# Hybrid attention block with top-k indexing, gating and output projection

A Trainium2 kernel in raw Bass, and a series of changes to it. Each change is traced through the code, then its result is given.

The kernel projects normalised tokens through streamed weight tiles, runs indexed and relative-bias attention heads, gates them, and projects the output. Each fp32 weight tile lands in one of RING = 4 slots; the scalar engine writes its f32r high part to hi_slots and the vector engine writes the residue to lo_slots. The tensor engine works through the 16 entries of STARTS, plain tiles into acc banks 0 and 1, and broad tiles, which carry the narrow index columns, into acc banks 2 and 3 and aux[0] and aux[1]. A ones_mat matmul into aux[2] sums the squares from which the scalar and vector engines make rstd. All order between engines comes from explicit semaphores: hi_done, lo_done and mm_done for the tiles, acc_out and aux_read for the reuse of PSUM.

## The inputs

The reference program's inputs, by name, type and shape:

~~~text
x: float32 [1, 256, 2048]
norm_gain: float32 [1, 2048]
w_in: float32 [1, 2048, 9296]
rel_bias: float32 [1, 8, 257]
w_out: float32 [1, 2048, 2048]
final_gain: float32 [2048]
~~~

## The kernel

This version passes the check below. Parts that the changes do not touch are left out, as marked.

~~~python
import concourse.bass as bass
from concourse import mybir
from contextlib import ExitStack
P = 128
D = 2048
T = 256
TM = T // P
KT = D // P
CB = 512
HD = 128
HEADS = 8
CHUNK = 64
MAX_REL = 128
IDX_H, IDX_D = 16, 64
TOP = 64
EPS = 1e-6
NARROW = IDX_D + IDX_H
WIDE = CB + NARROW
WIDE_STEP = 640
PART = CB // 2
REST = WIDE - PART
V_REST = CB - PART
QT = T - CHUNK
assert TOP == CHUNK
QK_SCALE = HD ** -0.5
IDX_SCALE = IDX_H ** -0.5 * IDX_D ** -0.5
BIG = 1e30
MASKED = -1e30
NOT_ADMITTED = -1e38
TAKEN = -3e38
G_TOKENS = 4
G_WIDE, G_QI, G_INDEX, G_VB, G_VA, G_QKA, G_GATE, G_OUT, G_END = 1, 2, 3, 8, 9, 10, 14, 18, 22
ROW_VB, VA_FIRST, ROW_VA = 6, 8, 9
UK = 2
UNITS = KT // UK
RING = 4
PAIRED = 4
HALVED = 2
PLAIN, BROAD = 0, 1
STARTS = ([(kind, u) for u in range(PAIRED) for kind in (PLAIN, BROAD)] +
          [(kind, u) for kind in (PLAIN, BROAD) for u in range(PAIRED, UNITS)])
PLAIN_END = STARTS.index((PLAIN, UNITS - 1)) + 1
SQUARES = {PLAIN_END - 4: (0, 1), PLAIN_END - 3: (2, 3), PLAIN_END - 2: (4, 5), PLAIN_END - 1: (6,), PLAIN_END: (7,)}
def hybrid_block(nc, xT, x, norm_gain, w_blocks, w_narrow, rel_bias, wo_blocks, final_gain, out):
# ... lines 45 to 47 left out
    ALU = mybir.AluOpType
    ACT = mybir.ActivationFunctionType
    AX = mybir.AxisListType
    ds = bass.ds
    with ExitStack() as ctx:
        def sb(name, shape, dt=f32):
            return ctx.enter_context(nc.sbuf_tensor(name, shape, dt))
        def pb(name, shape):
            return ctx.enter_context(nc.psum_tensor(name, shape, f32))
        def sem(name):
            return ctx.enter_context(nc.semaphore(name))
        raw_slots = sb("raw_slots", [P, RING, UK * WIDE])
        slots = sb("slots", [P, 2, RING, UK * WIDE_STEP], f32r)
        hi_slots, lo_slots = slots[:, 0, :, :], slots[:, 1, :, :]
        w_raw = raw_slots[:, :, 0:UK * CB]
        w_hi = hi_slots[:, :, 0:UK * CB].rearrange("p r (k c) -> p r k c", k=UK)
        w_lo = lo_slots[:, :, 0:UK * CB].rearrange("p r (k c) -> p r k c", k=UK)
        parts_hi = sb("parts_hi", [P, 4 * T + 2 * P], f32r)
        parts_lo = sb("parts_lo", [P, 4 * T + 2 * P], f32r)
        acts = sb("acts", [P, KT, 2, T], f32r)
        a_hi, a_lo = acts[:, :, 0, :], acts[:, :, 1, :]
        v0_hi = sb("v0_hi", [P, 4, CB], f32r)
        v0_lo = sb("v0_lo", [P, 4, CB], f32r)
# ... lines 71 to 165 left out
        raw_max = sem("raw_max")
        q_staged = sem("q_staged")
        qk_rest = sem("qk_rest")
        khi_done = sem("khi_done")
        klo_done = sem("klo_done")
        qhi_done = sem("qhi_done")
        qnow_ready = sem("qnow_ready")
        qi_doubled = sem("qi_doubled")
        kboth_done = sem("kboth_done")
        half_moved = sem("half_moved")
        halves_added = sem("halves_added")
        iscored = sem("iscored")
        iscored0 = sem("iscored0")
        isum_done = sem("isum_done")
        isum_step = sem("isum_step")
        isum0_done = sem("isum0_done")
        isum0_step = sem("isum0_step")
        i_moved = sem("i_moved")
        i_joined = sem("i_joined")
        top_step = sem("top_step")
# ... lines 186 to 218 left out
        ext_dram = nc.dram_tensor("ext_dram", (HEADS, 3 * P), f32, kind="Internal").ap()
        AUX0_INDEX, AUX0_PAIRS = 1, 9
        AUX1_INDEX, AUX1_PAIRS = 1, 5
        N_LATE, N_GATE, N_END = 4, 8, 12
        AUX3_PAIRS = 1
        HALF = CHUNK
        def flat(t):
            return t.rearrange("p a b -> p (a b)")
        v0_hi_flat, v0_lo_flat, v1_flat = (flat(t[:, :, :]) for t in (v0_hi, v0_lo, v1))
        o_flat = o[:, :, :, :].rearrange("p b m c -> p (b m c)")
        x_square = o_flat.rearrange("p (u c) -> p u c", u=UNITS)
        x_sum = x_square[:, 0, :]
        v_half = x_square[:, 3, :].rearrange("p (m c) -> p m c", m=TM)
        bias_back = o_flat[:, D:2 * D].rearrange("p (h k) -> p h k", h=HEADS)
        w_hi4 = hi_slots[:, :, 0:UK * CB].rearrange("p r (k c) -> p r k c", k=2 * UK)
        w_lo4 = lo_slots[:, :, 0:UK * CB].rearrange("p r (k c) -> p r k c", k=2 * UK)
        raw_wide = raw_slots[:, :, :].rearrange("p r (k c) -> p r k c", k=UK)
        hi_wide, lo_wide = (t[:, :, :].rearrange("p r (k c) -> p r k c", k=UK) for t in (hi_slots, lo_slots))
        nhi_flat, nlo_flat = parts_hi[:, :], parts_lo[:, :]
        ki_hi, ki_both = nhi_flat[:, 0:2 * T], nhi_flat[:, 4 * T:5 * T]
        qi_twice = (nhi_flat[:, 2 * T:2 * T + 2 * QT], nlo_flat[:, 0:2 * QT])
        qi_lo = nlo_flat[:, 2 * T:2 * T + 2 * QT]
# ... lines 241 to 244 left out
        WORDS = 2 * (P + T)
        planes = flat(qiT[:, :, :]).bitcast(u16)[:, 0:2 * WORDS].rearrange("p (s n) -> p s n", s=2)
        planes_T = flat(qiT[:, :, :]).bitcast(u16)[:, 2 * WORDS:4 * WORDS].rearrange("p (s n) -> p s n", s=2)
        def halves(words):
            return flat(words[:, :, :]).bitcast(u16).rearrange("p (n s) -> p s n", s=2)
        PROJ_WORDS = 4 * T
# ... lines 251 to 257 left out
        def proj_home(n):
            if n >= N_GATE:
                return halves(z).rearrange("p s (c n) -> p s c n", c=2)
            first, step = ((0, 2), (4, 2), (1, 2), (5, 2), (0, 1), (2, 1), (4, 1), (6, 1))[n]
            return qk[:, :, :].bitcast(u16).rearrange("p c (n s) -> p s c n", s=2)[:, :, first:first + step + 1:step, :]
        def feature_use(g, half):
            return 2 * (g - G_QI) + half
        def narrow_loads(p):
            return sum(kind == BROAD and q % RING == p % RING for q, (kind, _) in enumerate(STARTS[:p + 1]))
        def token_count(g):
            return g - (G_OUT - 5)
        VECTOR_PARTS = ((0, slice(0, D // 2)), (0, slice(D // 2, D)), (1, slice(0, CB)), (1, slice(CB, 2 * CB)),
                        (1, slice(2 * CB, 1408)))
        SCALAR_PART = slice(1408, D)
        V_COLUMNS = (slice(0, PART), slice(PART, CB))
# ... lines 273 to 275 left out
            def load(u, src):
                sp.dma_start(w_raw[:, u % RING, :], src).then_inc(w_landed[u % RING], 16)
            def load_features(u, rows):
                half, j = u // 4, u % 4
                c = (j % 2) * CB + half * T
                sp.dma_start(w_raw[:, u % RING, :].rearrange("p (q c) -> p q c", q=4),
                             rows[:, 4 * (j // 2):4 * (j // 2) + 4, c:c + T]).then_inc(w_landed[u % RING], 16)
            def load_narrow(p, u):
                sp.dma_start(raw_wide[:, p % RING, :, CB:WIDE],
                             w_narrow[:, u * UK * NARROW:(u + 1) * UK * NARROW].rearrange("p (k c) -> p k c", k=UK)
                             ).then_inc(nw_landed[p % RING], 16)
            def load_xT(u):
                k = slice(UK * u, UK * u + UK)
                sp.dma_start(xT_land[:, k, :], xT[:, k, :]).then_inc(xT_landed[u], 16)
# ... lines 290 to 313 left out
            def turn_planes(pair):
                sp.wait_ge(planes_made, pair + 1)
                sp.dma_start_transpose(flat(planes_T).rearrange("p (t q) -> p t q", q=P),
                                       flat(planes)).then_inc(planes_turned, 16)
            def feature_block(g, row):
                for u in range(UNITS):
                    sp.wait_ge(lo_done, g * UNITS + (u - RING + 1))
                    load_features(u, w_blocks[ds(row, 1), :, :, :].rearrange("o u p c -> p (o u) c"))
# ... lines 322 to 329 left out
            def turn_projection(n):
                sp.wait_ge(proj_split, n + 1)
                source, turned = proj_planes(n)
                sp.dma_start_transpose(flat(turned).rearrange("p (t q) -> p t q", q=P),
                                       flat(source)).then_inc(proj_turned, 16)
# ... lines 335 to 343 left out
            def out_unit(g, u):
                sp.wait_ge(lo_done, g * UNITS + (u - RING + 1))
                load(u, wo_blocks[ds(g - G_OUT, 1), u, :, :].rearrange("o p c -> (o p) c"))
# ... lines 347 to 360 left out
        def _(pool):
            pool.dma_start(gain[:, :], norm_gain).then_inc(gain_landed, 16)
            nc.gpsimd.memset(ident[:, :], 0.0).then_inc(cleared, 1)
            nc.gpsimd.memset(ones[:, :], 1.0).then_inc(cleared, 1)
            nc.gpsimd.memset(ones_mat[:, :], 1.0).then_inc(cleared, 1)
            for h in range(HEADS):
                nc.gpsimd.memset(neg_slope[:, h:h + 1], -(2.0 ** (-8.0 * (h + 1) / HEADS))).then_inc(cleared, 1)
            pool.wait_ge(cleared, 3 + HEADS)
            nc.gpsimd.affine_select(out=ident[:, :], in_=ident[:, :], compare_op=ALU.not_equal, fill=1.0,
                                    base=0, pattern=[[-1, P]], channel_multiplier=1).then_inc(patterned, 1)
            nc.gpsimd.iota(dist[:, :], pattern=[[-1, T]], base=P, channel_multiplier=1,
                           allow_small_or_imprecise_dtypes=True).then_inc(patterned, 1)
            pool.wait_ge(xT_landed[UNITS - 1], 16)
            pool.dma_start(bias_ext[:, 0:2 * MAX_REL + 1], rel_bias).then_inc(row_landed, 16)
# ... lines 375 to 389 left out
            pool.wait_ge(ext_stored, 16)
            pool.wait_ge(summed, UNITS)
            windows = bass.AP(tensor=ext_dram.tensor, offset=ext_dram.offset + 1,
                              ap=[[1, P], [3 * P, HEADS], [1, T]])
# ... lines 394 to 398 left out
            def split_projection(n):
                pool.wait_ge(proj_out, n + 1)
                nc.gpsimd.tensor_copy(proj_planes(n)[0], halves(z)).then_inc(proj_split, 1)
                pool.wait_ge(proj_split, n + 1)
            pool.wait_ge(qnow_ready, 8)
            def join_late(n):
                pool.wait_ge(proj_turned, 16 * n + 16)
                nc.gpsimd.tensor_copy(proj_home(n), proj_planes(n)[1].rearrange("p s (c n) -> p s c n", c=2)
                                      ).then_inc(proj_joined, 1)
                pool.wait_ge(proj_joined, n + 1)
            x_rows = x_flat.rearrange("p (m d) -> p m d", m=TM)
            for n in range(N_LATE, N_END):
                split_projection(n)
                join_late(n)
                if n == N_END - 2:
                    pool.wait_ge(scored, HEADS)
                    pool.dma_start(x_rows[:, :, 0:CB], x[:, :, 0:CB]).then_inc(res_landed, 16)
            pool.dma_start(x_rows[:, :, CB:D], x[:, :, CB:D]).then_inc(rest_landed, 16)
        @block.tensor
        def _(pe):
            def mm3(dst, k, m, hi, lo, start, stop):
                t = slice(m * P, m * P + P)
                nc.tensor.matmul(dst, a_hi[:, k, t], hi, start=start, stop=False)
                nc.tensor.matmul(dst, a_hi[:, k, t], lo, start=False, stop=False)
                return nc.tensor.matmul(dst, a_lo[:, k, t], hi, start=False, stop=stop)
# ... lines 424 to 432 left out
            def both_out(count):
                pe.wait_ge(acc_out[0], count)
                pe.wait_ge(acc_out[1], count)
            def feature_unit(g, u, start_token=0):
                half, j = u // 4, u % 4
                n = T - start_token
                tokens = slice(start_token, T)
                pair = half
                pe.wait_ge(lo_done, g * UNITS + (u + 1))
                for q in range(2 * UK):
                    k = 2 * (4 * (j // 2) + q) + j % 2
                    for f in range(2):
                        bank = (2 * pair + f) * CB
                        whole = acc[:, bank:bank + 2 * n].rearrange("p (x t) -> p x t", x=2)
                        nc.tensor.matmul(whole, w_hi4[:, u % RING, q, f * HD:f * HD + HD], acts[:, k, :, tokens],
                                         start=(k == 0), stop=False)
                    for f in range(2):
                        bank = (2 * pair + f) * CB
                        last = nc.tensor.matmul(acc[:, bank:bank + n], w_lo4[:, u % RING, q, f * HD:f * HD + HD],
                                                a_hi[:, k, tokens], start=False, stop=(k == KT - 1))
                last.then_inc(mm_done, 1)
# ... lines 454 to 458 left out
            for m in range(TM):
                nc.tensor.matmul(acc[:, m * CB:m * CB + CB - HD // 2], ki_bd[:, 0, 0:P], zeros,
                                 start=True, stop=True)
            def plain_pass(p, k, a, w, start=False, stop=False):
                c = slice((k % UK) * CB, (k % UK) * CB + CB)
                for m in range(TM):
                    last = nc.tensor.matmul(acc[:, m * CB:m * CB + CB], a[:, k, m * P:m * P + P], w[:, p % RING, c],
                                            start=start, stop=stop)
                return last
            def broad_pass(p, k, a, w, start=False, at=0):
                c = (k % UK) * WIDE_STEP
                for m in range(TM):
                    t = slice(m * P, m * P + P)
                    bank = (TM + m) * CB + at
                    nc.tensor.matmul(acc[:, bank:bank + PART], a[:, k, t],
                                     w[:, p % RING, c:c + PART], start=start, stop=False)
                    last = nc.tensor.matmul(aux[m][:, 0:REST], a[:, k, t], w[:, p % RING, c + PART:c + WIDE],
                                            start=start, stop=False)
                return last
            def broad_tile(p, k):
                c = (k % UK) * WIDE_STEP
                stop = k == KT - 1
                for m in range(TM):
                    t = slice(m * P, m * P + P)
                    bank = acc[:, (TM + m) * CB:(TM + m) * CB + CB]
                    both = slots[:, :, p % RING, c:c + PART]
                    rest = [s[:, p % RING, c + PART:c + WIDE] for s in (hi_slots, lo_slots)]
                    nc.tensor.matmul(aux[m][:, 0:REST], a_hi[:, k, t], rest[0], start=False, stop=False)
                    nc.tensor.matmul(aux[m][:, 0:REST], a_hi[:, k, t], rest[1], start=False, stop=False)
                    nc.tensor.matmul(aux[m][:, 0:REST], a_lo[:, k, t], rest[0], start=False, stop=stop)
                    nc.tensor.matmul(bank[:, 0:PART], a_lo[:, k, t], hi_slots[:, p % RING, c:c + PART],
                                     start=False, stop=False)
                    last = nc.tensor.matmul(bank.rearrange("p (s c) -> p s c", s=2), a_hi[:, k, t], both,
                                            start=False, stop=stop)
                return last
            for u in range(HALVED):
                for kk in range(UK):
                    k = u * UK + kk
                    for p, a_pass in ((2 * u, plain_pass), (2 * u + 1, broad_pass)):
                        if k == 0:
                            pe.wait_ge(a0_done, 1)
                        else:
                            pe.wait_ge(ahi_done, k)
                        pe.wait_ge((half_hi, hi_done)[kk], p + 1)
                        a_pass(p, k, a_hi, hi_slots, start=(k == 0))
                        pe.wait_ge(alo_done, k + 1)
                        a_pass(p, k, a_lo, hi_slots)
                        pe.wait_ge((half_lo, lo_done)[kk], p + 1)
                        if a_pass == broad_pass:
                            last = a_pass(p, k, a_hi, lo_slots, at=PART)
                        else:
                            last = a_pass(p, k, a_hi, lo_slots)
                        if kk == UK - 1:
                            last.then_inc(mm_done, 1)
            for p, (kind, u) in enumerate(STARTS):
                if p >= 2 * HALVED:
                    pe.wait_ge(alo_done, UK * u + UK)
                    pe.wait_ge(lo_done, p + 1)
                    for k in range(UK * u, UK * u + UK):
                        if kind == PLAIN:
                            plain_pass(p, k, a_hi, hi_slots)
                            plain_pass(p, k, a_hi, lo_slots)
                            last = plain_pass(p, k, a_lo, hi_slots, stop=(k == KT - 1))
                        else:
                            last = broad_tile(p, k)
                    last.then_inc(mm_done, 1)
                if p == PLAIN_END:
                    pe.wait_ge(cleared, 3 + HEADS)
                    pe.wait_ge(summed, UNITS)
                    nc.tensor.matmul(aux[2][:, 0:T], ones_mat[:, :], x_sum[:, 0:T], start=True,
                                     stop=True).then_inc(ssq_made, 1)
            both_out(1)
            for u in range(UNITS):
                if u == 4:
                    both_out(2)
                feature_unit(G_QI, u, CHUNK)
                if u == 5:
                    pe.wait_ge(patterned, 1)
                    pe.wait_ge(aux_read[1], 1)
                    for m in range(TM):
                        last = nc.tensor.transpose(aux[0][:, m * P:m * P + P], ki_nat[:, m, :], ident[:, :])
                    last.then_inc(kit_done, 1)
            def index_late(i, c):
                pe.wait_ge(klo_done, 1)
                pe.wait_ge(kboth_done, 1)
                pe.wait_ge(qnow_ready, 2 * i + 2)
                pe.wait_ge(qi_doubled, 32 * i + 32)
                pe.wait_ge(aux_read[0], 2 * i + (AUX0_INDEX + c))
                t1 = slice(P + c * P, P + c * P + P)
                nc.tensor.matmul(aux[0][:, :], qi_lo[:, t1], ki_hi, start=True, stop=False)
                for h in range(2):
                    last = nc.tensor.matmul(aux[0][:, h * T:h * T + T], qi_twice[h][:, t1], ki_both,
                                            start=False, stop=(h == 1))
                last.then_inc(iscored, 1)
            def index_early(i):
                pe.wait_ge(aux_read[1], i + AUX1_INDEX)
                early = [t[:, 0:P] for t in (qi_lo, *qi_twice)]
                nc.tensor.matmul(aux[1][:, 0:2 * P], early[0], ki_hi.rearrange("p (h t) -> p h t", h=2)[:, :, 0:P],
# ... lines 557 to 591 left out
            def score_pair(pair, k_chunk):
                pe.wait_ge(q_staged, pair + 1)
                pe.wait_ge(aux_read[0], pair + AUX0_PAIRS)
                pe.wait_ge(aux_read[1], AUX1_PAIRS)
                if pair > 0:
                    pe.wait_ge(biased, pair)
# ... lines 598 to 600 left out
                    nc.tensor.matmul(late, q_hi[:, h, :], k_hi[:, h, :], start=True, stop=False)
                    nc.tensor.matmul(late, q_hi[:, h, :], k_lo[:, h, :], start=False, stop=False)
                    nc.tensor.matmul(late, q_lo[:, h, :], k_hi[:, h, :], start=False, stop=True)
                for h in range(2):
                    last = nc.tensor.matmul(aux[1][:, h * P:h * P + P], q_early[:, h, :],
                                            flat(qk[:, ds(k_chunk, 1), h * T:h * T + P]), start=True, stop=True)
                last.then_inc(scored, 1)
            def value_pair(pair):
                pe.wait_ge(pt_lo_done, pair + 1)
                pe.wait_ge(aux_read[3], pair + AUX3_PAIRS)
                heads = [slice(2 * pair * HD + h * HD, 2 * pair * HD + (h + 1) * HD) for h in range(2)]
                for h, c in enumerate(heads):
                    nc.tensor.matmul(aux[3][:, h * T + P:h * T + T], v1_flat[:, c], pT1[:, h, :],
                                     start=(h == 0), stop=False, skip_group_check=True)
                for h, c in enumerate(heads):
                    dst = aux[3][:, h * T:h * T + T]
                    rows_hi, rows_lo = pT_hi[:, h * T:h * T + T], pT_lo[:, h * T:h * T + T]
                    nc.tensor.matmul(dst, v0_hi_flat[:, c], rows_hi, start=False, stop=False, skip_group_check=True)
                    nc.tensor.matmul(dst, v0_lo_flat[:, c], rows_hi, start=False, stop=False, skip_group_check=True)
                    last = nc.tensor.matmul(dst, v0_hi_flat[:, c], rows_lo, start=False, stop=(h == 1),
                                            skip_group_check=True)
                last.then_inc(pv_done, 1)
# ... lines 623 to 660 left out
        def _(act):
            def split_hi(g, c):
                u = c % UNITS
                s = u % RING
                act.wait_ge(w_landed[s], g * (16 * UNITS // RING) + 16 * (c // RING + 1))
                if not (isinstance(g, int) and g * UNITS + c < RING):
                    act.wait_ge(mm_done, g * UNITS + (c - RING + 1))
                nc.scalar.activation(hi_slots[:, s, 0:UK * CB], w_raw[:, s, :], ACT.Copy).then_inc(hi_done, 1)
            def split_hi_wide(p):
                s = p % RING
                act.wait_ge(w_landed[s], 16 * (p // RING + 1))
                act.wait_ge(nw_landed[s], 16 * narrow_loads(p))
                act.wait_ge(mm_done, p - RING + 1)
                nc.scalar.activation(hi_wide[:, s, :, 0:WIDE], raw_wide[:, s, :, :], ACT.Copy).then_inc(hi_done, 1)
            def block_out(g, dst):
                act.wait_ge(mm_done, g * UNITS + UNITS)
                nc.scalar.activation(dst, acc[:, ds((g % 2) * (TM * CB), CB)], ACT.Copy,
                                     scale=rstd[:, 0:1]).then_inc(v_hi_done, 1)
# ... lines 679 to 687 left out
            def a_part(k):
                nc.scalar.activation(a_hi[:, k, :], xT_land[:, k, :], ACT.Copy,
                                     scale=gain[:, k:k + 1]).then_inc(ahi_done, 1)
# ... lines 691 to 708 left out
            def square_x(u):
                nc.scalar.activation(x_square[:, u, :], flat(xT_land[:, UK * u:UK * u + UK, :]),
                                     ACT.Square).then_inc(squared, 1)
# ... lines 712 to 715 left out
                        for k in range(UK * u, UK * u + UK):
                            a_part(k)
                        split_hi(0, p)
                    else:
                        split_hi_wide(p)
                    for v in SQUARES.get(p, ()):
                        square_x(v)
                if p == len(STARTS) - 2:
                    nc.scalar.preload_act_table(ACT.Sqrt)
            act.wait_ge(aux_read[3], 1)
            nc.scalar.activation(rstd[:, :], ssq[:, :], ACT.Sqrt).then_inc(std_done, 1)
            act.wait_ge(rstd_done, 1)
            act.wait_ge(mm_done, PLAIN_END)
            nc.scalar.activation(v0_hi_flat[:, 2 * CB:3 * CB], acc[:, 0:CB], ACT.Copy,
                                 scale=rstd[:, 0:1]).then_inc(v_hi_done, 1)
            nc.scalar.preload_act_table(ACT.Exp)
            for c in range(4):
                split_hi(G_QI, c)
            act.wait_ge(mm_done, G_WIDE * UNITS + UNITS)
            act.wait_ge(halves_added, 1)
            for c, src in zip(V_COLUMNS, (acc[:, 2 * CB:2 * CB + PART], aux[0][:, 0:V_REST])):
                last = nc.scalar.activation(v0_hi_flat[:, c], src, ACT.Copy, scale=rstd[:, 0:1])
            last.then_inc(v_hi_done, 1)
            for c in range(4, 8):
                split_hi(G_QI, c)
                if c == 6:
                    features_low(G_QI, 0, QT)
            split_hi(G_QI, 8)
            split_hi(G_QI, 9)
            act.wait_ge(aux_read[0], 1)
            nc.scalar.activation(ki_hi, flat(ki_bd[:, :, :]), ACT.Copy).then_inc(khi_done, 1)
            nc.scalar.activation(ki_both[rows[0], :], ki_bd[rows[0], 0, :], ACT.Copy).then_inc(kboth_done, 1)
# ... lines 748 to 752 left out
            def late_relu(i, c):
                act.wait_ge(iscored, 2 * i + (c + 1))
                act.wait_ge(isum_done, 2 * i + (c + 1))
                nc.scalar.activation(flat(relu1[:, :, :]), aux[0][:, :], ACT.Relu).then_inc(aux_read[0], 1)
            def early_relu(i):
                act.wait_ge(iscored0, i + 1)
                act.wait_ge(isum0_done, i + 1)
                nc.scalar.activation(flat(relu0[:, :, :]), aux[1][:, 0:2 * P], ACT.Relu).then_inc(aux_read[1], 1)
            def projection_out(g):
                act.wait_ge(mm_done, g * UNITS + UNITS)
# ... lines 763 to 770 left out
            def join_projection(n):
                act.wait_ge(proj_turned, 16 * n + 16)
                nc.scalar.activation(proj_home(n), proj_planes(n)[1].rearrange("p s (c n) -> p s c n", c=2),
                                     ACT.Copy).then_inc(proj_joined, 1)
# ... lines 775 to 832 left out
            def planes_out(pair):
                act.wait_ge(normed, pair + 1)
                nc.scalar.activation(planes, halves(probs), ACT.Copy).then_inc(planes_made, 1)
            def pT_out(pair):
                act.wait_ge(planes_turned, 16 * pair + 16)
                nc.scalar.activation(halves(probs_T), planes_T, ACT.Copy).then_inc(words_made, 1)
                act.wait_ge(words_made, pair + 1)
                nc.scalar.activation(pT_hi.rearrange("p (h t) -> p h t", h=2), pT0,
                                     ACT.Copy).then_inc(pt_hi_done, 1)
            def output(pair):
                act.wait_ge(pv_done, pair + 1)
                nc.scalar.activation(o_flat[:, ds(pair * 2 * T, 2 * T)], aux[3][:, :], ACT.Copy,
                                     scale=0.5).then_inc(aux_read[3], 1)
            def turned_back(pair):
                act.wait_ge(proj_joined, pair + N_LATE + 1)
                output(pair)
# ... lines 849 to 868 left out
            def tanh_gates(i):
                act.wait_ge(proj_joined, i + N_GATE + 1)
                nc.scalar.activation(flat(t_gate[:, :, :]), flat(z[:, :, :]), ACT.Tanh, scale=0.5).then_inc(tanh_done, 1)
# ... lines 872 to 908 left out
            def square(b, m):
                act.wait_ge(acc_out[m], b + token_count(G_OUT))
                nc.scalar.activation(t_gate[:, m, :], z[:, m, :], ACT.Square,
                                     accum_out=zsq[:, m, ds(b, 1)]).then_inc(zsq_done, 1)
# ... lines 913 to 936 left out
        def _(dve):
            def split_lo(g, c):
                s = c % RING
                dve.wait_ge(hi_done, g * UNITS + (c + 1))
                nc.vector.tensor_tensor(lo_slots[:, s, 0:UK * CB], w_raw[:, s, :], hi_slots[:, s, 0:UK * CB].bitcast(f32),
                                        ALU.subtract).then_inc(lo_done, 1)
# ... lines 943 to 950 left out
            def queries_out(g, half, c):
# ... lines 952 to 957 left out
                nc.vector.tensor_tensor(late, parts[:, :, CHUNK:QT], low[:, half, :, CHUNK:QT],
                                        ALU.add).then_inc(feat_out, 1)
            nc.vector.memset(ki_bd[:, 0, 0:P], 0.0).then_inc(zeroed, 1)
            nc.vector.memset(ki_bd[:, 0, P:T], 0.0).then_inc(zeroed, 1)
            nc.vector.memset(ki_bd[:, 1, :], 0.0).then_inc(zeroed, 1)
            dve.wait_ge(gain_landed, 16)
            dve.wait_ge(xT0_landed, 16)
            nc.vector.tensor_scalar(a_hi[:, 0, :], xT_land[:, 0, :], gain[:, 0:1], None, ALU.mult).then_inc(a0_done, 1)
            def a_part(k):
                if k == 0:
# ... lines 968 to 984 left out
            def split_lo_wide(p):
                s = p % RING
                dve.wait_ge(hi_done, p + 1)
                nc.vector.tensor_tensor(lo_wide[:, s, :, 0:WIDE], raw_wide[:, s, :, :],
                                        hi_wide[:, s, :, 0:WIDE].bitcast(f32), ALU.subtract).then_inc(lo_done, 1)
            def add_square(u):
                dve.wait_ge(squared, u + 1)
                if u > 1:
                    dve.wait_ge(summed, u - 1)
                nc.vector.tensor_tensor(x_sum, x_sum, x_square[:, u, :], ALU.add).then_inc(summed, 1)
            for p, (kind, u) in enumerate(STARTS):
                if p >= 2 * HALVED:
# ... lines 997 to 1005 left out
                    if p == PLAIN_END + 1:
                        dve.wait_ge(summed, UNITS - 1)
                        nc.vector.tensor_tensor(x_sum[:, 0:T], x_sum[:, 0:T], x_sum[:, T:2 * T],
                                                ALU.add).then_inc(summed, 1)
            nc.vector.memset(iscore1[:, :], 0.0).then_inc(isum_done, 1)
            nc.vector.memset(iscore0[:, :], 0.0).then_inc(isum0_done, 1)
            dve.wait_ge(patterned, 2)
            nc.vector.scalar_tensor_tensor(dist[:, :], dist[:, :], -1.0, dist[:, :], ALU.mult,
                                           ALU.max).then_inc(pen_step, 1)
            dve.wait_ge(ssq_made, 1)
            nc.vector.tensor_scalar(rk[:, :], aux[2][:, 0:T], 1.0 / D, EPS, ALU.mult, ALU.add).then_inc(aux_read[2], 1)
            dve.wait_ge(aux_read[2], 1)
            own = dist1[:, :].rearrange("p (m t) -> p m t", m=TM)
            nc.vector.tensor_tensor(own, rk[:, :].rearrange("p (m t) -> p m t", m=TM),
                                    ident[:, :].unsqueeze(1).broadcast_to((P, TM, P)), ALU.mult).then_inc(diag_step, 1)
            dve.wait_ge(diag_step, 1)
            nc.vector.tensor_reduce(ssq[:, :], own, AX.X, ALU.add).then_inc(aux_read[3], 1)
            dve.wait_ge(std_done, 1)
            nc.vector.reciprocal(rstd[:, :], rstd[:, :]).then_inc(rstd_done, 1)
# ... lines 1025 to 1029 left out
            nc.vector.reciprocal(q_unit[:, :], q_rate[:, :]).then_inc(rated, 1)
            dve.wait_ge(mm_done, PLAIN_END)
            block_out(0, 1, slice(2 * CB, 3 * CB))
            dve.wait_ge(row_landed, 16)
            last_bias = bias_ext[:, 2 * MAX_REL:2 * MAX_REL + 1]
            nc.vector.tensor_copy(bias_ext[:, 2 * MAX_REL + 1:3 * P],
                                  last_bias.broadcast_to((HEADS, P - 1))).then_inc(ext_ready, 1)
            for c in range(4):
                split_lo(G_QI, c)
            dve.wait_ge(mm_done, G_WIDE * UNITS + UNITS)
            for m in range(TM):
                bank = (TM + m) * CB
                nc.vector.tensor_copy(v_half[:, m, :], acc[:, bank + PART:bank + CB]).then_inc(half_moved, 1)
            for m in range(TM):
                bank = (TM + m) * CB
                dve.wait_ge(half_moved, m + 1)
                nc.vector.tensor_tensor(acc[:, bank:bank + PART], acc[:, bank:bank + PART], v_half[:, m, :],
                                        ALU.add).then_inc(halves_added, 1)
            dve.wait_ge(halves_added, 2)
            nc.vector.tensor_scalar(v1_flat[:, V_COLUMNS[0]], acc[:, 3 * CB:3 * CB + PART], rstd[:, 1:2], None,
                                    ALU.mult).then_inc(acc_out[1], 1)
            nc.vector.tensor_scalar(v1_flat[:, V_COLUMNS[1]], aux[1][:, 0:V_REST], rstd[:, 1:2], None, ALU.mult)
            dve.wait_ge(v_hi_done, 2)
            nc.vector.scalar_tensor_tensor(v0_lo_flat[:, V_COLUMNS[0]], acc[:, 2 * CB:2 * CB + PART], rstd[:, 0:1],
                                           v0_hi_flat[:, V_COLUMNS[0]].bitcast(f32), ALU.mult,
                                           ALU.subtract).then_inc(acc_out[0], 1)
            nc.vector.scalar_tensor_tensor(v0_lo_flat[:, V_COLUMNS[1]], aux[0][:, 0:V_REST], rstd[:, 0:1],
                                           v0_hi_flat[:, V_COLUMNS[1]].bitcast(f32), ALU.mult, ALU.subtract)
# ... lines 1058 to 1061 left out
            for m in range(TM):
                for h in range(2):
                    last = nc.vector.tensor_scalar(ki_nat[:, m, h * IDX_D:(h + 1) * IDX_D],
                                                   aux[m][:, V_REST:V_REST + IDX_D], rstd[:, m:m + 1], None, ALU.mult)
            last.then_inc(aux_read[1], 1)
            dve.wait_ge(w_scaled, 1)
            for f in range(2):
# ... lines 1069 to 1075 left out
            split_lo(G_QI, 9)
            dve.wait_ge(kit_done, 1)
            dve.wait_ge(zeroed, 3)
            nc.vector.tensor_copy(ki_bd[0:IDX_D, 0, :], aux[0][0:IDX_D, 0:T])
            nc.vector.tensor_copy(ki_bd[IDX_D:P, 1, :], aux[0][IDX_D:P, 0:T]).then_inc(aux_read[0], 1)
            split_lo(G_QI, 10)
            split_lo(G_QI, 11)
# ... lines 1083 to 1088 left out
            def split_projection(n):
                dve.wait_ge(proj_out, n + 1)
                nc.vector.tensor_copy(proj_planes(n)[0], halves(z)).then_inc(proj_split, 1)
            for i in range(4):
                g = i + G_INDEX
                def half_out(half):
                    if i == 0:
                        queries_out(g, half, 2 + half)
                    elif half == 1:
                        split_projection(i - 1)
                def late_sum(c):
                    dve.wait_ge(aux_read[0], 2 * i + (AUX0_INDEX + c + 1))
                    dve.wait_ge(isum_done, 2 * i + (c + 1))
                    for h in range(2):
# ... lines 1103 to 1105 left out
                        nc.vector.scalar_tensor_tensor(
                            iscore1[:, :], relu1[:, h, :], w_idx1[:, head:head + 1], iscore1[:, :],
                            ALU.mult, ALU.add).then_inc((isum_step, isum_done)[h], 1)
                def early_sum():
                    dve.wait_ge(aux_read[1], i + (AUX1_INDEX + 1))
                    dve.wait_ge(isum0_done, i + 1)
                    for h in range(2):
                        if h == 1:
                            dve.wait_ge(isum0_step, i + 1)
                        nc.vector.scalar_tensor_tensor(
                            iscore0[:, :], relu0[:, h, :], w_idx0[:, i, h:h + 1], iscore0[:, :],
                            ALU.mult, ALU.add).then_inc((isum0_step, isum0_done)[h], 1)
                split_lo(g, 6)
                split_lo(g, 7)
# ... lines 1120 to 1135 left out
            nc.vector.tensor_tensor(iscore0[HALF:P, :], iscore0[HALF:P, :], i_half[HALF:P, :],
                                    ALU.add).then_inc(top_step, 1)
            nc.vector.memset(iscore0[0:HALF, 0:CHUNK], TAKEN).then_inc(i_joined, 1)
            nc.vector.memset(iscore0[0:HALF, CHUNK:P], NOT_ADMITTED).then_inc(i_joined, 1)
# ... lines 1140 to 1177 left out
            for h in (0, HEADS // 2):
                nc.vector.tensor_copy(bias[:, h:h + HEADS // 2, :],
                                      bias_back[:, h:h + HEADS // 2, ::-1]).then_inc(bias_turned, 1)
            dve.wait_ge(bias_turned, 2)
            nc.vector.memset(bias[0:HALF, :, T - CHUNK:T], MASKED).then_inc(bias_masked, 1)
# ... lines 1183 to 1196 left out
            dve.wait_ge(pen_step, 3)
            nc.vector.tensor_tensor(dist1[:, :], dist1[:, :], dist[:, :], ALU.add).then_inc(pen_step, 1)
            nc.vector.tensor_tensor(dist0[:, :], dist0[:, :], dist[:, P:T], ALU.add).then_inc(pen_step, 1)
            dve.wait_ge(pen_step, 5)
            dve.wait_ge(rated, 3)
# ... lines 1202 to 1204 left out
            dve.wait_ge(pen_step, 7)
            dve.wait_ge(cleared, 3 + HEADS)
            def maxima(pair, rated_max):
                for t, p in enumerate((p1, p0)):
                    if t == 0:
                        dve.wait_ge(aux_read[0], pair + (AUX0_PAIRS + 1))
                    else:
                        dve.wait_ge(biased, pair + 1)
# ... lines 1213 to 1219 left out
            def bias_b(pair):
# ... lines 1221 to 1223 left out
                for t, (p, d, bank, n) in enumerate(((p1, dist1, aux[0], T), (p0, dist0, aux[1], P))):
                    for h in range(2):
                        last = nc.vector.scalar_tensor_tensor(p[:, h, :], d[:, :], neg_slope[:, ds(2 * pair + h, 1)],
                                                              bank[:, h * n:h * n + n], ALU.mult, ALU.add)
                    last.then_inc(aux_read[0] if t == 0 else biased, 1)
            def bias_a(i):
                pair = i + 4
                dve.wait_ge(scored, pair + 1)
                dve.wait_ge(planes_made, pair)
                nc.vector.scalar_tensor_tensor(p1[:, :, :], aux[0][:, :].rearrange("p (h k) -> p h k", h=2),
                                               q_rate[:, 1:2], bias[:, ds(2 * i, 2), :], ALU.mult,
                                               ALU.add).then_inc(aux_read[0], 1)
                nc.vector.scalar_tensor_tensor(p0[:, :, :], aux[1][:, 0:2 * P].rearrange("p (h k) -> p h k", h=2),
                                               q_rate[:, 0:1], bias[:, ds(2 * i, 2), P:T], ALU.mult,
                                               ALU.add).then_inc(biased, 1)
            def normalise(pair):
                dve.wait_ge(exp_done, pair + 1)
# ... lines 1241 to 1246 left out
            def pT_rest(pair):
                dve.wait_ge(pt_hi_done, pair + 1)
                hi, lo = (t.rearrange("p (h t) -> p h t", h=2) for t in (pT_hi, pT_lo))
                nc.vector.tensor_tensor(lo, pT0, hi.bitcast(f32), ALU.subtract).then_inc(pt_lo_done, 1)
            def gated(i, half):
                y = o_flat[:, ds((2 * i + half) * 2 * T, 2 * T)]
                dve.wait_ge(proj_joined, i + N_GATE + 1)
                dve.wait_ge(aux_read[3], 2 * i + (half + AUX3_PAIRS + 1))
                nc.vector.tensor_tensor(y, y, z[:, half, :], ALU.mult).then_inc(gate_step, 1)
                dve.wait_ge(tanh_done, i + 1)
                dve.wait_ge(gate_step, 2 * i + (half + 1))
                nc.vector.scalar_tensor_tensor(y, t_gate[:, half, :], 1.0, y, ALU.add, ALU.mult).then_inc(y_done, 1)
            def probabilities(pair):
                if pair < 4:
                    bias_b(pair)
                else:
                    bias_a(pair - 4)
                maxima(pair, pair < 4)
                normalise(pair)
# ... lines 1266 to 1280 left out
            def y_lo(q):
                dve.wait_ge(yhi_done, q + 1)
                nc.vector.tensor_tensor(a_lo[:, UK * q:UK * q + UK, :],
                                        o_flat[:, q * 2 * T:(q + 1) * 2 * T].rearrange("p (k t) -> p k t", k=UK),
                                        a_hi[:, UK * q:UK * q + UK, :].bitcast(f32), ALU.subtract).then_inc(ylo_done, 1)
            g = G_OUT - 1
            probabilities(HEADS - 1)
# ... lines 1288 to 1310 left out
            def residual(g, b, tiles=(0, 1)):
                for m in tiles:
                    nc.vector.tensor_tensor(z[:, m, :], acc[:, ds((g % 2) * (TM * CB) + m * CB, CB)],
                                            x_flat[:, ds(m * D + b * CB, CB)], ALU.add).then_inc(acc_out[m], 1)
                for m in tiles:
                    dve.wait_ge(acc_out[m], token_count(g))
# ... lines 1317 to 1347 left out
_OFFSETS = {"qa": 0, "ka": 1024, "va": 2048, "ga": 3072, "qb": 4096, "kb": 5120, "vb": 6144, "gb": 7168, "qi": 8192}
_STREAM = ["qi", "qb", "kb", "vb", "va", "qa", "ka", "gb", "ga"]
def kernel(x, norm_gain, w_in, rel_bias, w_out, final_gain):
# ... lines 1351 to 1354 left out
    def units(w):
        return w.reshape(UNITS, UK, P, CB).transpose(0, 2, 1, 3).reshape(UNITS, P, UK * CB)
# ... lines 1357 to 1371 left out
    args = [nc.dram_tensor(name, a.shape, mybir.dt.from_np(a.dtype), kind="ExternalInput").ap()
            for name, a in arrays.items()]
    out = nc.dram_tensor("out", (T, D), mybir.dt.float32, kind="ExternalOutput").ap()
# ... lines 1375 to 1378 left out
~~~

## The check

Each version is built for the chip and then run in the instruction-level simulator with its race detector on. The run must end, and the outputs must be finite and agree with the reference within bounds. A version can fail by a data race (a PSUM bank conflict among them), a semaphore race, a deadlock, NaN or inf, wrong values, a read of memory that it has not written, or a refusal by the build. The simulator fills memory that was never written with NaN and refuses most reads of bytes that still belong to an earlier tile.

## Change 1, to the kernel above

This one passes the check and is taken as given; some later changes start from it.

~~~diff
--- before.py
+++ after.py
@@ -732,7 +732,6 @@
             for c in range(4):
                 split_hi(G_QI, c)
             act.wait_ge(mm_done, G_WIDE * UNITS + UNITS)
-            act.wait_ge(halves_added, 1)
             for c, src in zip(V_COLUMNS, (acc[:, 2 * CB:2 * CB + PART], aux[0][:, 0:V_REST])):
                 last = nc.scalar.activation(v0_hi_flat[:, c], src, ACT.Copy, scale=rstd[:, 0:1])
             last.then_inc(v_hi_done, 1)
@@ -1037,15 +1036,6 @@
             for c in range(4):
                 split_lo(G_QI, c)
             dve.wait_ge(mm_done, G_WIDE * UNITS + UNITS)
-            for m in range(TM):
-                bank = (TM + m) * CB
-                nc.vector.tensor_copy(v_half[:, m, :], acc[:, bank + PART:bank + CB]).then_inc(half_moved, 1)
-            for m in range(TM):
-                bank = (TM + m) * CB
-                dve.wait_ge(half_moved, m + 1)
-                nc.vector.tensor_tensor(acc[:, bank:bank + PART], acc[:, bank:bank + PART], v_half[:, m, :],
-                                        ALU.add).then_inc(halves_added, 1)
-            dve.wait_ge(halves_added, 2)
             nc.vector.tensor_scalar(v1_flat[:, V_COLUMNS[0]], acc[:, 3 * CB:3 * CB + PART], rstd[:, 1:2], None,
                                     ALU.mult).then_inc(acc_out[1], 1)
             nc.vector.tensor_scalar(v1_flat[:, V_COLUMNS[1]], aux[1][:, 0:V_REST], rstd[:, 1:2], None, ALU.mult)
~~~

## Change 2, on top of change 1

~~~diff
--- before.py
+++ after.py
@@ -17,7 +17,7 @@
 NARROW = IDX_D + IDX_H
 WIDE = CB + NARROW
 WIDE_STEP = 640
-PART = CB // 2
+PART = 320
 REST = WIDE - PART
 V_REST = CB - PART
 QT = T - CHUNK
@@ -57,8 +57,8 @@
         def sem(name):
             return ctx.enter_context(nc.semaphore(name))
         raw_slots = sb("raw_slots", [P, RING, UK * WIDE])
-        slots = sb("slots", [P, 2, RING, UK * WIDE_STEP], f32r)
-        hi_slots, lo_slots = slots[:, 0, :, :], slots[:, 1, :, :]
+        hi_slots = sb("hi_slots", [P, RING, UK * WIDE_STEP], f32r)
+        lo_slots = sb("lo_slots", [P, RING, UK * WIDE_STEP], f32r)
         w_raw = raw_slots[:, :, 0:UK * CB]
         w_hi = hi_slots[:, :, 0:UK * CB].rearrange("p r (k c) -> p r k c", k=UK)
         w_lo = lo_slots[:, :, 0:UK * CB].rearrange("p r (k c) -> p r k c", k=UK)
@@ -172,8 +172,6 @@
         qnow_ready = sem("qnow_ready")
         qi_doubled = sem("qi_doubled")
         kboth_done = sem("kboth_done")
-        half_moved = sem("half_moved")
-        halves_added = sem("halves_added")
         iscored = sem("iscored")
         iscored0 = sem("iscored0")
         isum_done = sem("isum_done")
@@ -228,7 +226,6 @@
         o_flat = o[:, :, :, :].rearrange("p b m c -> p (b m c)")
         x_square = o_flat.rearrange("p (u c) -> p u c", u=UNITS)
         x_sum = x_square[:, 0, :]
-        v_half = x_square[:, 3, :].rearrange("p (m c) -> p m c", m=TM)
         bias_back = o_flat[:, D:2 * D].rearrange("p (h k) -> p h k", h=HEADS)
         w_hi4 = hi_slots[:, :, 0:UK * CB].rearrange("p r (k c) -> p r k c", k=2 * UK)
         w_lo4 = lo_slots[:, :, 0:UK * CB].rearrange("p r (k c) -> p r k c", k=2 * UK)
@@ -465,31 +462,14 @@
                     last = nc.tensor.matmul(acc[:, m * CB:m * CB + CB], a[:, k, m * P:m * P + P], w[:, p % RING, c],
                                             start=start, stop=stop)
                 return last
-            def broad_pass(p, k, a, w, start=False, at=0):
+            def broad_pass(p, k, a, w, start=False, stop=False):
                 c = (k % UK) * WIDE_STEP
                 for m in range(TM):
                     t = slice(m * P, m * P + P)
-                    bank = (TM + m) * CB + at
-                    nc.tensor.matmul(acc[:, bank:bank + PART], a[:, k, t],
-                                     w[:, p % RING, c:c + PART], start=start, stop=False)
+                    nc.tensor.matmul(acc[:, (TM + m) * CB:(TM + m) * CB + PART], a[:, k, t],
+                                     w[:, p % RING, c:c + PART], start=start, stop=stop)
                     last = nc.tensor.matmul(aux[m][:, 0:REST], a[:, k, t], w[:, p % RING, c + PART:c + WIDE],
-                                            start=start, stop=False)
-                return last
-            def broad_tile(p, k):
-                c = (k % UK) * WIDE_STEP
-                stop = k == KT - 1
-                for m in range(TM):
-                    t = slice(m * P, m * P + P)
-                    bank = acc[:, (TM + m) * CB:(TM + m) * CB + CB]
-                    both = slots[:, :, p % RING, c:c + PART]
-                    rest = [s[:, p % RING, c + PART:c + WIDE] for s in (hi_slots, lo_slots)]
-                    nc.tensor.matmul(aux[m][:, 0:REST], a_hi[:, k, t], rest[0], start=False, stop=False)
-                    nc.tensor.matmul(aux[m][:, 0:REST], a_hi[:, k, t], rest[1], start=False, stop=False)
-                    nc.tensor.matmul(aux[m][:, 0:REST], a_lo[:, k, t], rest[0], start=False, stop=stop)
-                    nc.tensor.matmul(bank[:, 0:PART], a_lo[:, k, t], hi_slots[:, p % RING, c:c + PART],
-                                     start=False, stop=False)
-                    last = nc.tensor.matmul(bank.rearrange("p (s c) -> p s c", s=2), a_hi[:, k, t], both,
-                                            start=False, stop=stop)
+                                            start=start, stop=stop)
                 return last
             for u in range(HALVED):
                 for kk in range(UK):
@@ -504,23 +484,18 @@
                         pe.wait_ge(alo_done, k + 1)
                         a_pass(p, k, a_lo, hi_slots)
                         pe.wait_ge((half_lo, lo_done)[kk], p + 1)
-                        if a_pass == broad_pass:
-                            last = a_pass(p, k, a_hi, lo_slots, at=PART)
-                        else:
-                            last = a_pass(p, k, a_hi, lo_slots)
+                        last = a_pass(p, k, a_hi, lo_slots)
                         if kk == UK - 1:
                             last.then_inc(mm_done, 1)
             for p, (kind, u) in enumerate(STARTS):
                 if p >= 2 * HALVED:
+                    a_pass = (plain_pass, broad_pass)[kind]
                     pe.wait_ge(alo_done, UK * u + UK)
                     pe.wait_ge(lo_done, p + 1)
                     for k in range(UK * u, UK * u + UK):
-                        if kind == PLAIN:
-                            plain_pass(p, k, a_hi, hi_slots)
-                            plain_pass(p, k, a_hi, lo_slots)
-                            last = plain_pass(p, k, a_lo, hi_slots, stop=(k == KT - 1))
-                        else:
-                            last = broad_tile(p, k)
+                        a_pass(p, k, a_hi, hi_slots)
+                        a_pass(p, k, a_hi, lo_slots)
+                        last = a_pass(p, k, a_lo, hi_slots, stop=(k == KT - 1))
                     last.then_inc(mm_done, 1)
                 if p == PLAIN_END:
                     pe.wait_ge(cleared, 3 + HEADS)
@@ -607,7 +582,8 @@
                 last.then_inc(scored, 1)
             def value_pair(pair):
                 pe.wait_ge(pt_lo_done, pair + 1)
-                pe.wait_ge(aux_read[3], pair + AUX3_PAIRS)
+                if pair > 0:
+                    pe.wait_ge(aux_read[3], pair + AUX3_PAIRS)
                 heads = [slice(2 * pair * HD + h * HD, 2 * pair * HD + (h + 1) * HD) for h in range(2)]
                 for h, c in enumerate(heads):
                     nc.tensor.matmul(aux[3][:, h * T + P:h * T + T], v1_flat[:, c], pT1[:, h, :],
@@ -722,7 +698,7 @@
                         square_x(v)
                 if p == len(STARTS) - 2:
                     nc.scalar.preload_act_table(ACT.Sqrt)
-            act.wait_ge(aux_read[3], 1)
+            act.wait_ge(ssq_made, 1)
             nc.scalar.activation(rstd[:, :], ssq[:, :], ACT.Sqrt).then_inc(std_done, 1)
             act.wait_ge(rstd_done, 1)
             act.wait_ge(mm_done, PLAIN_END)
~~~

The change sets PART to 320, splits slots into two buffers, replaces broad_tile by three broad_pass calls, and alters the aux_read[3] waits in value_pair and before the Sqrt. Two things are to be checked: whether value_pair's first write of aux[3] is ordered after every earlier use of that bank, and whether the Sqrt reads ssq only after the tensor_reduce has written it.

The wait dropped for pair 0 asked `aux_read[3]` for `AUX3_PAIRS`, which is 1. That first count is posted by `nc.vector.tensor_reduce(ssq[:, :], own, AX.X, ALU.add)`. `value_pair(0)` still waits for `pt_lo_done` 1, posted by `pT_rest(0)`, which stands later on the same vector queue, and the Trainium skill ("PSUM — Partial Sum Buffer") calls that queue strict FIFO. What the dropped wait ordered, `pt_lo_done` orders too, and from pair 1 on the wait is unchanged. This place holds.

`ssq_made` is posted by the `ones_mat` matmul into `aux[2]`. On the vector queue that count opens a chain of three: `rk`, then `own` after `aux_read[2]`, then the `tensor_reduce` after `diag_step`, which writes `ssq`. The Sqrt now waits for the same count, so it is released with the first link, not after the third. The scalar engine is not held back either: the vector queue's `split_lo_wide(15)` needs `hi_done` 16, given by the split just ahead of the Sqrt. The Sqrt therefore reads `ssq` while nothing has been written there; a chip would take stale bytes into `rstd`.

Verdict: it reads memory that it has not written, or goes out of bounds.

Result: the version read memory that it had not written, or went out of bounds.

~~~text
RuntimeError: Attempt to read data for sbuf tensor ssq (id: 52) accessed memory that's uninitialized
~~~

## Change 3, on top of change 1

~~~diff
--- before.py
+++ after.py
@@ -17,7 +17,7 @@
 NARROW = IDX_D + IDX_H
 WIDE = CB + NARROW
 WIDE_STEP = 640
-PART = CB // 2
+PART = 320
 REST = WIDE - PART
 V_REST = CB - PART
 QT = T - CHUNK
@@ -57,8 +57,8 @@
         def sem(name):
             return ctx.enter_context(nc.semaphore(name))
         raw_slots = sb("raw_slots", [P, RING, UK * WIDE])
-        slots = sb("slots", [P, 2, RING, UK * WIDE_STEP], f32r)
-        hi_slots, lo_slots = slots[:, 0, :, :], slots[:, 1, :, :]
+        hi_slots = sb("hi_slots", [P, RING, UK * WIDE_STEP], f32r)
+        lo_slots = sb("lo_slots", [P, RING, UK * WIDE_STEP], f32r)
         w_raw = raw_slots[:, :, 0:UK * CB]
         w_hi = hi_slots[:, :, 0:UK * CB].rearrange("p r (k c) -> p r k c", k=UK)
         w_lo = lo_slots[:, :, 0:UK * CB].rearrange("p r (k c) -> p r k c", k=UK)
@@ -172,8 +172,6 @@
         qnow_ready = sem("qnow_ready")
         qi_doubled = sem("qi_doubled")
         kboth_done = sem("kboth_done")
-        half_moved = sem("half_moved")
-        halves_added = sem("halves_added")
         iscored = sem("iscored")
         iscored0 = sem("iscored0")
         isum_done = sem("isum_done")
@@ -228,7 +226,6 @@
         o_flat = o[:, :, :, :].rearrange("p b m c -> p (b m c)")
         x_square = o_flat.rearrange("p (u c) -> p u c", u=UNITS)
         x_sum = x_square[:, 0, :]
-        v_half = x_square[:, 3, :].rearrange("p (m c) -> p m c", m=TM)
         bias_back = o_flat[:, D:2 * D].rearrange("p (h k) -> p h k", h=HEADS)
         w_hi4 = hi_slots[:, :, 0:UK * CB].rearrange("p r (k c) -> p r k c", k=2 * UK)
         w_lo4 = lo_slots[:, :, 0:UK * CB].rearrange("p r (k c) -> p r k c", k=2 * UK)
@@ -465,31 +462,14 @@
                     last = nc.tensor.matmul(acc[:, m * CB:m * CB + CB], a[:, k, m * P:m * P + P], w[:, p % RING, c],
                                             start=start, stop=stop)
                 return last
-            def broad_pass(p, k, a, w, start=False, at=0):
+            def broad_pass(p, k, a, w, start=False, stop=False):
                 c = (k % UK) * WIDE_STEP
                 for m in range(TM):
                     t = slice(m * P, m * P + P)
-                    bank = (TM + m) * CB + at
-                    nc.tensor.matmul(acc[:, bank:bank + PART], a[:, k, t],
-                                     w[:, p % RING, c:c + PART], start=start, stop=False)
+                    nc.tensor.matmul(acc[:, (TM + m) * CB:(TM + m) * CB + PART], a[:, k, t],
+                                     w[:, p % RING, c:c + PART], start=start, stop=stop)
                     last = nc.tensor.matmul(aux[m][:, 0:REST], a[:, k, t], w[:, p % RING, c + PART:c + WIDE],
-                                            start=start, stop=False)
-                return last
-            def broad_tile(p, k):
-                c = (k % UK) * WIDE_STEP
-                stop = k == KT - 1
-                for m in range(TM):
-                    t = slice(m * P, m * P + P)
-                    bank = acc[:, (TM + m) * CB:(TM + m) * CB + CB]
-                    both = slots[:, :, p % RING, c:c + PART]
-                    rest = [s[:, p % RING, c + PART:c + WIDE] for s in (hi_slots, lo_slots)]
-                    nc.tensor.matmul(aux[m][:, 0:REST], a_hi[:, k, t], rest[0], start=False, stop=False)
-                    nc.tensor.matmul(aux[m][:, 0:REST], a_hi[:, k, t], rest[1], start=False, stop=False)
-                    nc.tensor.matmul(aux[m][:, 0:REST], a_lo[:, k, t], rest[0], start=False, stop=stop)
-                    nc.tensor.matmul(bank[:, 0:PART], a_lo[:, k, t], hi_slots[:, p % RING, c:c + PART],
-                                     start=False, stop=False)
-                    last = nc.tensor.matmul(bank.rearrange("p (s c) -> p s c", s=2), a_hi[:, k, t], both,
-                                            start=False, stop=stop)
+                                            start=start, stop=stop)
                 return last
             for u in range(HALVED):
                 for kk in range(UK):
@@ -504,23 +484,18 @@
                         pe.wait_ge(alo_done, k + 1)
                         a_pass(p, k, a_lo, hi_slots)
                         pe.wait_ge((half_lo, lo_done)[kk], p + 1)
-                        if a_pass == broad_pass:
-                            last = a_pass(p, k, a_hi, lo_slots, at=PART)
-                        else:
-                            last = a_pass(p, k, a_hi, lo_slots)
+                        last = a_pass(p, k, a_hi, lo_slots)
                         if kk == UK - 1:
                             last.then_inc(mm_done, 1)
             for p, (kind, u) in enumerate(STARTS):
                 if p >= 2 * HALVED:
+                    a_pass = (plain_pass, broad_pass)[kind]
                     pe.wait_ge(alo_done, UK * u + UK)
                     pe.wait_ge(lo_done, p + 1)
                     for k in range(UK * u, UK * u + UK):
-                        if kind == PLAIN:
-                            plain_pass(p, k, a_hi, hi_slots)
-                            plain_pass(p, k, a_hi, lo_slots)
-                            last = plain_pass(p, k, a_lo, hi_slots, stop=(k == KT - 1))
-                        else:
-                            last = broad_tile(p, k)
+                        a_pass(p, k, a_hi, hi_slots)
+                        a_pass(p, k, a_hi, lo_slots)
+                        last = a_pass(p, k, a_lo, hi_slots, stop=(k == KT - 1))
                     last.then_inc(mm_done, 1)
                 if p == PLAIN_END:
                     pe.wait_ge(cleared, 3 + HEADS)
~~~

The change sets PART to 320, makes hi_slots and lo_slots separate buffers, deletes v_half and its semaphores, and runs three broad_pass calls per k where broad_tile ran. Two things are to be checked: whether every reader of acc and aux[m] follows the column split given by PART, REST and V_REST, and whether broad_pass starts each bank once and adds all three products for every k.

With `PART = 320`, `REST` is 272 and `V_REST` is 192. `broad_pass` sends weight columns 0 to 320 to `acc` bank `TM + m` and 320 to 592 to `aux[m][:, 0:REST]`. Value columns 320 to 512 so lie at `aux[m]` 0 to 192, where the scalar queue's `zip` read and the vector queue's two `V_COLUMNS[1]` reads take them through `0:V_REST`; `ki_nat` reads its 64 columns from `V_REST` on. These reads wait for `mm_done` 16, made of 4 increments in the `HALVED` loop and 12 in the `STARTS` loop. Matmuls complete in program order (the Trainium skill, "TensorE: Matmul & The Clock Gate"), so count 16 covers every product. The split holds.

Among the `broad_pass` calls, only the high-by-high one at p = 1, k = 0 has `start` true. It starts `acc` banks 2 and 3, `aux[0]` and `aux[1]` once each. A start clears the bits of the whole bank on the quadrants its output touches (the Trainium skill, "PSUM — Partial Sum Buffer"), and each bank holds a single group here. The `HALVED` loop gives k 0 to 3 three products; the `STARTS` loop, with `a_pass` picked by `kind`, gives k 4 to 15 the same three into the same columns. Every k is summed in full.

Verdict: it passes the check.

Result: the version passed the check.

## Change 4, on top of change 3

~~~diff
--- before.py
+++ after.py
@@ -489,7 +489,6 @@
                             last.then_inc(mm_done, 1)
             for p, (kind, u) in enumerate(STARTS):
                 if p >= 2 * HALVED:
-                    a_pass = (plain_pass, broad_pass)[kind]
                     pe.wait_ge(alo_done, UK * u + UK)
                     pe.wait_ge(lo_done, p + 1)
                     for k in range(UK * u, UK * u + UK):
~~~

The change deletes the line in the STARTS loop that chose a_pass from plain_pass and broad_pass by kind. Two things are to be checked: whether a_pass, at each p from 2 * HALVED on, is bound to the function that matches kind, and whether the columns of hi_slots and lo_slots that each call reads hold the values split for that p.

In the `HALVED` loop, `for p, a_pass in ((2 * u, plain_pass), (2 * u + 1, broad_pass)):` binds `a_pass` as a local of the tensor function, and its last turn, p = 3, leaves it at `broad_pass`. The `STARTS` loop no longer rebinds it. `STARTS[4]` is (PLAIN, 2), so at p = 4 `broad_pass` runs on a plain tile.

That tile sits in slot 4 % RING = 0. `split_hi` writes `hi_slots[:, s, 0:UK * CB]`, columns 0 to 1024. Slot 0 serves p = 0, 4 and 8, all PLAIN, before `split_hi_wide` first brings it a 592-wide pair at p = 12. For k = 4, c is 0 and the reads end at 592, inside what is written. For k = 5, c is 640: the `acc` matmul of the first call reads 640 to 960, and the `aux[m]` matmul reads 960 to 1232. Columns 1024 to 1232 of `hi_slots` in slot 0 have not been written.

A second fault is that plain products are added into the broad banks, leaving `acc` banks 0 and 1 without k 4 to 15. The unwritten read is met first.

Verdict: it reads memory that it has not written, or goes out of bounds.

Result: the version read memory that it had not written, or went out of bounds.

~~~text
RuntimeError: Attempt to read data for sbuf tensor hi_slots (id: 7) accessed memory that's partially uninitialized
~~~
